# A change to a kernel

A Trainium2 kernel in raw Bass. Each change is traced through the code before it is run; then its result is given, and at the end why.

## The inputs

From the reference program:

~~~python
D_MODEL = 2048
BATCH = 1
SEQ = 256
DEPTH = 1
N_ATT_HEADS = 8
HEAD_DIM = 128
ATT_WIDTH = N_ATT_HEADS * HEAD_DIM
DILATED_PATTERNS = ((128, 1), (512, 4), (2048, 16))
ATT_BLOCK = 128
N_SGU_GROUPS = 8
SGU_WIDTH = 1024
SGU_GROUP_DIM = SGU_WIDTH // N_SGU_GROUPS
SGU_CHUNK = 128
N_BRANCHES = 2
BRANCH_WIDTH = 1024
IN_COLS = 3 * ATT_WIDTH + 2 * SGU_WIDTH + N_BRANCHES * D_MODEL
N_REL_BUCKETS = 32
REL_MAX_DISTANCE = 2048
N_EXPERTS = 16
N_EXPERT_GROUPS = 4
EXPERTS_PER_GROUP = N_EXPERTS // N_EXPERT_GROUPS
TOP_K = 2
D_EXPERT = 1024
DEEPNORM_ALPHA = (2 * DEPTH) ** 0.25
DEEPNORM_BETA = (8 * DEPTH) ** -0.25
LN_EPS = 1e-5
N_MOD = 6
kernel_name = "hybrid_dilated_sgu_grouped_moe_deepnorm"
_drawn_inputs = setup_inputs
def setup_inputs(seed: int = 0) -> dict:
    key = jax.random.key(seed)
    ks = jax.random.split(key, 24)
    nrm = lambda k, shape, s: jax.random.normal(k, shape, jnp.float32) * s
    D, L = D_MODEL, DEPTH
    return {
        'x': nrm(ks[0], (BATCH, SEQ, D), 1.0),
        'c': nrm(ks[1], (BATCH, D), 1.0),
        'rel_bias': nrm(ks[2], (N_REL_BUCKETS, N_ATT_HEADS), 0.5),
        'router_w': nrm(ks[3], (D, N_EXPERTS), D ** -0.5),
        'router_b': nrm(ks[4], (N_EXPERTS,), 0.01),
        'ada_w': nrm(ks[5], (L, D, N_MOD * D), D ** -0.5),
        'ada_b': nrm(ks[6], (L, N_MOD * D), 0.02),
        'w_in': nrm(ks[7], (L, D, IN_COLS), D ** -0.5),
        'sgu_ln_g': 1.0 + nrm(ks[8], (L, SGU_WIDTH), 0.02),
        'sgu_ln_b': nrm(ks[9], (L, SGU_WIDTH), 0.02),
        'sgu_w': nrm(ks[10], (L, N_SGU_GROUPS, SGU_CHUNK, SGU_CHUNK), SGU_CHUNK ** -0.5),
        'sgu_b': 1.0 + nrm(ks[11], (L, N_SGU_GROUPS, SGU_CHUNK), 0.02),
        'w_branch': nrm(ks[12], (L, N_BRANCHES, BRANCH_WIDTH, D), BRANCH_WIDTH ** -0.5),
        'w_out': nrm(ks[13], (L, D, D), DEEPNORM_BETA * D ** -0.5),
        'ln1_g': 1.0 + nrm(ks[14], (L, D), 0.02),
        'ln1_b': nrm(ks[15], (L, D), 0.02),
        'ln2_g': 1.0 + nrm(ks[16], (L, D), 0.02),
        'ln2_b': nrm(ks[17], (L, D), 0.02),
        'exp_w_gate': nrm(ks[18], (L, N_EXPERTS, D, D_EXPERT), D ** -0.5),
        'exp_w_up': nrm(ks[19], (L, N_EXPERTS, D, D_EXPERT), D ** -0.5),
        'exp_w_down': nrm(ks[20], (L, N_EXPERTS, D_EXPERT, D), DEEPNORM_BETA * D_EXPERT ** -0.5),
    }
def setup_inputs(seed=0):
    import zlib
    import numpy as np
    out = dict(_drawn_inputs(seed))
    spreads = {}
    factors = {'router_b': 8.0,
     'sgu_ln_g': 3.626,
     'sgu_ln_b': 8.0,
     'sgu_b': 3.578,
     'ln2_g': 2.903,
     'ln2_b': 2.827}
    for name, (base, spread) in spreads.items():
        noise = np.random.default_rng([zlib.crc32(name.encode()), seed]).standard_normal(out[name].shape)
        drawn = base * np.exp(spread * noise) if base else spread * noise
        out[name] = __import__('jax').numpy.asarray(drawn.astype(out[name].dtype))
    for name, factor in factors.items():
        out[name] = (out[name] * factor).astype(out[name].dtype)
    return out
~~~

## The kernel

This version passes the check below. Parts that the changes do not touch are left out, as marked.

~~~python
from contextlib import ExitStack
import concourse.bass as bass
from concourse import mybir
F32 = mybir.dt.float32
I32 = mybir.dt.int32
ALU = mybir.AluOpType
ACT = mybir.ActivationFunctionType
AX_X = mybir.AxisListType.X
P = 128
D = 2048
T = 256
TT = T // P
KC = D // P
H = 8
G = 8
MOD = 6
NE = 16
NG = 4
F = 1024
PATTERNS = ((128, 1), (512, 4), (2048, 16))
BUCKETS = 32
ALPHA = 2.0 ** 0.25
EPS = 1e-5
QSCALE = float(P) ** -0.5
UW = 512
RING = 3
SLOT = KC * UW
CAP = 64
EXTRA = {1: (64, 32, 2), 2: (96, 32, 3), 3: (128, 64, 4), 4: (192, 64, 7)}
LEVELS = ((1,), (2,), (3, 4))
GRP = 4
TOE = 384
FAR = 1024.0
W_UNITS = ([("q", 0), ("q", 1), ("k", 0), ("k", 1), ("v", 0), ("v", 1), ("u", 0), ("u", 1), ("z", 0), ("z", 1)]
           + [(kind, j) for j in range(4) for kind in ("gate0", "gate1", "branch")]
           + [("out", j) for j in range(4)])
IN_COL = {"q": 0, "k": 1024, "v": 2048, "u": 3072, "z": 4096, "gate0": 5120, "gate1": 7168}
SH1, SC1, G1, SH2, SC2, G2 = range(MOD)
ADA_UNITS = [(m, j) for j in range(4) for m in (SC1, SH1)] + [(m, j) for m in (G1, SC2, SH2, G2) for j in range(4)]
ADA_FIRST = 8
STREAM = [("ada", a) for a in range(ADA_FIRST)]
for _i in range(len(W_UNITS)):
    STREAM.append(("w", _i))
    if ADA_FIRST + _i < len(ADA_UNITS):
        STREAM.append(("ada", ADA_FIRST + _i))
AT = {u: n for n, u in enumerate(STREAM)}
NFRONT = len(STREAM)
NW = len(W_UNITS)
E_UNITS = 6
JOBS = [(i, m) for i, (kind, _) in enumerate(W_UNITS) for m in range(4 if kind == "branch" else 2)]
JOB = {im: n for n, im in enumerate(JOBS)}
def by_dve(n):
    return W_UNITS[JOBS[n][0]][0] in ("branch", "out")
def evictions(n):
    return sum(by_dve(k) == by_dve(n) for k in range(n + 1))
SCHEDULE = []
ADA_ROWS = {(1, 0): range(0, 6), (1, 1): range(6, 12), (0, 0): range(12, KC)}
_att = 0
for _i, (_kind, _j) in enumerate(W_UNITS):
    for _m in range(4 if _kind == "branch" else 2):
        for _h in range(2):
            SCHEDULE.append(("part", _i, _m, _h))
            _a = ADA_FIRST + _i - (_m == 0)
            if (_m, _h) in ADA_ROWS and ADA_FIRST <= _a < len(ADA_UNITS):
                SCHEDULE.append(("adapart", _a, ADA_ROWS[_m, _h]))
            if _i >= 6 and _att < H + 2:
                SCHEDULE.append(("att", _att))
                _att += 1
    if 1 <= _i <= len(ADA_UNITS) - ADA_FIRST:
        SCHEDULE.append(("ada", ADA_FIRST + _i - 1))
    if _i == 9:
        SCHEDULE.append(("norm",))
    if _i == 11:
        SCHEDULE += [("mix", m) for m in range(4)]
def strips(x):
    return P // (CAP if x == 0 else EXTRA[x][1])
def rounds(x):
    return 4 // strips(x)
def pe_count(x, event):
    a = 2 * rounds(x) + 1
    return {"oneT": a, "h0": a + 1, "t0": a + 2, "h1": a + 3, "t1": a + 4, "y0": a + 5, "s0": a + 6, "y1": a + 7,
            "all": a + 8}[event]
def act_count(x, event):
    a = rounds(x) + 1
    return {"oneT": a, "h0": a + 1, "t0": a + 2, "h1": a + 3, "all": a + 4}[event]
def dve_count(x, event):
    a = 2 * rounds(x) + 1
    return {"tokens": a, "h0": a + 1, "h1": a + 2, "y0": a + 3, "s0": a + 4, "y1": a + 5, "all": a + 6}[event]
BANK_JOBS = 4 + 4 * GRP
def program(nc, x_tok_d, x_T_d, c_T_d, rel_bias_d, router_w_d, router_b_d, ada_w_d, ada_b_d, w_in_d,
            sgu_g_d, sgu_b_d, sgu_wT_d, sgu_bias_d, w_branch_d, w_out_d, ln1_g_d, ln1_b_d, ln2_g_d, ln2_b_d,
            w_gate_d, w_up_d, w_down_d, square_d, slots_d, buckets_d, out_d):
    with ExitStack() as ctx:
        def sb(name, cols, dt=F32, parts=P):
            return ctx.enter_context(nc.sbuf_tensor(name, [parts, cols], dt))
        def sem(name):
            return ctx.enter_context(nc.semaphore(name))
        ring = sb("ring", RING * SLOT)
        region_a = sb("region_a", KC * T)
        region_b = sb("region_b", KC * T)
# ... lines 101 to 116 left out
        cond_pad = sb("cond_pad", KC * 32)
# ... lines 118 to 124 left out
        psum = [ctx.enter_context(nc.psum_tensor(f"bank{i}", [P, 512], F32)) for i in range(8)]
        def slot(n):
            return ring[:, (n % RING) * SLOT:(n % RING + 1) * SLOT]
        ident = square[:, 0:P]
        upper = square[:, P:2 * P]
        xmT = region_a[:, :].rearrange("p (k t) -> p k t", t=T)
# ... lines 131 to 168 left out
        ada_row = [ada_rows[:, 0:UW], ada_rows[:, UW:]]
# ... lines 170 to 192 left out
        toe_row = region_f[0:H, 0:TOE]
        buckets = region_f[0:BUCKETS + 1, TOE:2 * TOE]
        rel = sb("rel", H, parts=BUCKETS + 1)
        toe_dram = nc.dram_tensor("toe_dram", (H, P, TOE), F32, kind="Internal")
        loaded = [sem(f"ring_loaded{i}") for i in range(RING)]
        slot_freed = sem("slot_seen_free_by_sp")
        extra_end = {e: sem(f"extra_section_end_{e}") for e in ("pe", "act", "dve")}
        used_ac = sem("first_unit_of_pair_used")
        s_c = sem("c_loaded")
        s_xT = sem("xT_loaded")
        s_const = sem("const_loaded")
        s_rel = sem("rel_loaded")
        s_sguw = sem("sguw_loaded")
# ... lines 206 to 212 left out
        s_out = sem("out_stored")
        s_ones = sem("ones_set")
        s_relone = sem("rel_one_set")
        s_toep = sem("toeplitz_row_summed")
        s_toer = sem("toeplitz_row_ready")
        s_cond = sem("cond_ready")
        ada_mm = sem("ada_multiplied_by_pe")
        ada_acc = sem("ada_acc_ready")
        s_pad = sem("cond_pad_zeroed")
        ada_sum = sem("ada_summed")
        ada_out = sem("ada_taken_dve")
        ada_outa = sem("ada_taken_act")
        s_sc2 = sem("scale2_ready")
        xm_ready = sem("xm_ready")
        causal = sem("gating_causal")
        link_dve = sem("dve_link")
        job_full = sem("job_full")
        act_emptied = sem("job_emptied_act")
        dve_emptied = sem("job_emptied_dve")
        sc_full = sem("scores_full")
        sc_taken = sem("scores_taken")
        s_max = sem("row_max_ready")
        s_exp = sem("exp_ready")
        p_norm = sem("probs_ready")
        pt_full = sem("probsT_full")
        pt_taken = sem("probsT_taken")
        o_full = sem("att_full")
        o_taken = sem("att_taken")
        z_var = sem("gating_var_ready")
# ... lines 242 to 264 left out
        m_full = [sem("bank6_full"), sem("bank7_full")]
        m_taken = [sem("bank6_taken"), sem("bank7_taken")]
        h_full = sem("h_full")
        h_silu = sem("h_silu")
        hid_ready = sem("hid_ready")
        y_full = sem("y_full")
        y_ready = sem("y_ready")
        x_pe = [None] + [sem(f"extra{x}_pe") for x in EXTRA]
        x_act = [None] + [sem(f"extra{x}_act") for x in EXTRA]
        x_dve = [None] + [sem(f"extra{x}_dve") for x in EXTRA]
        out_ready = sem("out_ready")
        block = ctx.enter_context(nc.Block())
        def unit_loaded(eng, n):
            eng.wait_ge(loaded[n % RING], 32 * (n // RING + 1))
        def e_unit_loaded(eng, g, t):
            n = NFRONT + t
            eng.wait_ge(loaded[n % RING], g * (32 * GRP * E_UNITS // RING) + 32 * (n // RING + 1))
        def unit_used(eng, n):
            kind, i = STREAM[n]
            if kind == "w":
                eng.wait_ge(job_full, JOB[i, 3 if W_UNITS[i][0] == "branch" else 1] + 1)
            elif i < ADA_FIRST:
                eng.wait_ge(ada_mm, i + 1)
            else:
                eng.wait_ge(ada_acc, i + 1)
        @block.sync
        def _(sp):
            sp.dma_start(cT[:, :], c_T_d).then_inc(s_c, 16)
            for n, (kind, i) in enumerate(STREAM):
                if n >= RING:
                    unit_used(sp, n - RING)
                if kind == "ada":
                    m, j = ADA_UNITS[i]
                    src, col = ada_w_d, m * D + j * UW
                elif W_UNITS[i][0] == "branch":
                    src, col = w_branch_d, W_UNITS[i][1] * UW
                elif W_UNITS[i][0] == "out":
                    src, col = w_out_d, W_UNITS[i][1] * UW
                else:
                    src, col = w_in_d, IN_COL[W_UNITS[i][0]] + W_UNITS[i][1] * UW
                dst = slot(n).rearrange("p (k n) -> p k n", n=UW)
                for h in range(2):
                    rows = src[h * 1024:(h + 1) * 1024, col:col + UW].rearrange("(k p) n -> p k n", p=P)
                    sp.dma_start(dst[:, 8 * h:8 * h + 8, :], rows).then_inc(loaded[n % RING], 16)
            def load_unit(g, t):
                e, s = g * GRP + t // E_UNITS, t % E_UNITS
                n = NFRONT + t
                for h in range(2):
                    if s < 4:
                        j, half = s // 2, s % 2
                        dst = slot(n).rearrange("p (k u n) -> p k u n", k=8, u=2)[:, :, h, :]
                        src = (w_gate_d, w_up_d)[h][bass.ds(e, 1), half * 1024:(half + 1) * 1024, j * 512:(j + 1) * 512]
                    else:
                        q = s - 4
                        dst = slot(n).rearrange("p (k n) -> p k n", k=8)[:, 4 * h:4 * h + 4, :]
                        src = w_down_d[bass.ds(e, 1), h * 512:(h + 1) * 512, q * 1024:(q + 1) * 1024]
                    sp.dma_start(dst, src.rearrange("o (k p) n -> p (o k) n", p=P)).then_inc(loaded[n % RING], 16)
            def unit_multiplied(g, t):
                ne, s = g * GRP + t // E_UNITS, t % E_UNITS
                done = (used_ac, h_full, used_ac, h_full, y_full, y_full)[s]
                sp.wait_ge(done, ne * 2 + (1, 1, 2, 2, 1, 2)[s])
                sp.sem_inc(slot_freed, 1)
            for t in range(RING):
                unit_used(sp, NFRONT + t - RING)
                load_unit(0, t)
            units = GRP * E_UNITS
# ... lines 331 to 337 left out
            unit_multiplied(NE // GRP - 1, units - RING)
            sp.dma_start(ln2g, ln2_g_d.to_broadcast([P, D])).then_inc(s_ln2, 16)
            sp.dma_start(ln2b, ln2_b_d.to_broadcast([P, D])).then_inc(s_ln2, 16)
            for a in range(TT):
                sp.wait_ge(out_ready, a + 1)
                sp.dma_start(out_d[a * P:(a + 1) * P, :], acc[:, a, :]).then_inc(s_out, 16)
            sp.wait_ge(s_out, 16 * TT)
        @block.gpsimd
        def _(pool):
            pool.memset(eps[:, :], EPS).then_inc(s_ones, 1)
            pool.memset(ones[:, :], 1.0).then_inc(s_ones, 1)
            pool.memset(cond_pad[:, :], 0.0).then_inc(s_pad, 1)
            pool.wait_ge(s_sguw, 16)
            w3 = sgu_wT[:, :].rearrange("p (g t) -> p g t", g=G)
            pool.affine_select(out=w3, in_=w3, compare_op=ALU.is_ge, fill=0.0, base=0,
                               pattern=[[0, G], [1, P]], channel_multiplier=-1).then_inc(causal, 1)
        def sum_bank(x, a, c):
            spare = psum[4] if x == 4 else psum[EXTRA[x][2]]
            four = (psum[6], psum[7], psum[5], spare)
            if strips(x) == 4:
                if a is None:
                    return four[c][:, :].rearrange("p (a n) -> p a n", a=TT)
                return four[c][:, a * 256:(a + 1) * 256]
            return four[2 * a + c][:, :]
        def joined(eng, name, count, extra, total):
            def level(n):
                xs = LEVELS[n]
# ... lines 365 to 378 left out
        def bank_of(x, n):
            return psum[n] if x == 0 else psum[EXTRA[x][2]]
        def expert_pe(pe, mm, g, le, count):
            ne = g * GRP + le
            def tokens(x, k):
                return xe[:, k, le * CAP:(le + 1) * CAP] if x == 0 else xx[x][:, k, :]
            def gate_up(x, j, half):
                w = slot(NFRONT + le * E_UNITS + 2 * j + half).rearrange("p (k u n) -> p k u n", k=8, u=2)
                n, m = P // strips(x), 512 // strips(x)
                for k in range(8):
                    for c in range(strips(x)):
                        last = nc.tensor.matmul(bank_of(x, j)[n * c:n * c + n, 0:2 * m], tokens(x, 8 * half + k),
                                                w[:, k, :, m * c:m * c + m],
                                                start=(half == 0 and k == 0), stop=(half == 1 and k == 7),
                                                tile_position=(0, n * c), skip_group_check=True)
                return last
            def down(x, q, ks):
                w = slot(NFRONT + le * E_UNITS + 4 + q).rearrange("p (k n) -> p k n", k=8)
                n, m = P // strips(x), 1024 // strips(x)
                for k in ks:
                    for c in range(strips(x)):
                        last = nc.tensor.matmul(bank_of(x, q)[n * c:n * c + n, 0:m], hidT[x][:, k, :],
                                                w[:, k, m * c:m * c + m], start=(k == 0), stop=(k == 7),
                                                tile_position=(0, n * c), skip_group_check=True)
                return last
            def turn(src, blocks=2):
                for b in range(blocks):
                    last = nc.tensor.transpose(psum[5][:, b * P:(b + 1) * P], src[:, b * P:(b + 1) * P], ident)
                return last
            def scatter(bank, x, y, c, a):
                n = P // strips(x)
                return nc.tensor.matmul(bank, back[x][n * c:n * c + n, a, :], y[n * c:n * c + n, :],
                                        start=True, stop=True, tile_position=(n * c, 0))
            def extra(sec):
                def run(x):
                    xp, xa, xd = x_pe[x], x_act[x], x_dve[x]
                    R, C = rounds(x), strips(x)
                    n = P // C
                    own = bank_of(x, 0)
                    def p(event):
                        return ne * pe_count(x, "all") + pe_count(x, event)
                    def a_(event):
                        return ne * act_count(x, "all") + act_count(x, event)
                    def d(event):
                        return ne * dve_count(x, "all") + dve_count(x, event)
# ... lines 424 to 475 left out
            def extras(sec):
                joined(pe, "pe", count, extra(sec),
                       (lambda x: pe.sem_inc(x_pe[x], pe_count(x, "all"))) if sec == "F" else None)
# ... lines 479 to 513 left out
            for q in range(2):
                pe.wait_ge(y_ready, ne * 2 + 3 + q)
                for a in range(TT):
                    for c in range(2):
                        pe.wait_ge(m_taken[c], g * BANK_JOBS + 4 * (le + 1) + 1 + 2 * q + a)
                        scatter(psum[6 + c][:, :], 0, ysb[q], c, a).then_inc(m_full[c], 1)
        @block.tensor
        def _(pe):
            def mm(out, lhsT, rhs, start, stop):
                return nc.tensor.matmul(out, lhsT, rhs, start=start, stop=stop)
            def ada_step(a):
                m, j = ADA_UNITS[a]
                b = a - ADA_FIRST
                src = ada_row[a % 2]
                pe.wait_ge(ada_acc, a + 1)
                if 1 <= a <= ADA_FIRST:
                    pe.wait_ge(ada_out, a)
                elif a > ADA_FIRST:
                    pe.wait_ge(ada_outa, b)
                pick = ident[0:MOD * 4, 4 * m + j:4 * m + j + 1]
                if m in (G1, G2):
                    mm(psum[7][:, :], ones[:, :], src, True, False)
                    last = mm(psum[7][:, :], pick.to_broadcast([MOD * 4, P]), ada_bias[0:MOD * 4, :], False, True)
                else:
                    for c in range(4):
                        cols = slice(c * P, (c + 1) * P)
                        mm(psum[7][:, c:c + 1], src[:, cols], ones[:, 0:1], True, False)
                        last = mm(psum[7][:, c:c + 1], ada_bias[0:MOD * 4, cols], pick, False, True)
                last.then_inc(ada_sum, 1)
            def ada_multiply(a):
                n = AT["ada", a]
                unit_loaded(pe, n)
                if a >= 2:
                    pe.wait_ge(ada_acc, a - 1)
                w = slot(n).rearrange("p (k n) -> p k n", n=UW)
                for k in range(KC):
                    c = k % 4
                    last = nc.tensor.matmul(psum[a % 2][32 * c:32 * c + 32, :], cond_pad[:, 32 * k:32 * k + 32],
                                            w[:, k, :], start=(k < 4), stop=(k >= KC - 4), tile_position=(0, 32 * c))
                last.then_inc(ada_mm, 1)
            pe.wait_ge(s_cond, 2)
            ada_multiply(0)
            pe.wait_ge(s_ones, 2)
            pe.wait_ge(s_const, 32)
            for a in range(1, ADA_FIRST):
                ada_multiply(a)
                ada_step(a - 1)
                if a == 4:
                    pe.wait_ge(s_rel, 32)
                    pe.wait_ge(s_relone, 1)
                    mm(psum[4][0:H, 0:TOE], rel[:, :], buckets, True, True).then_inc(s_toep, 1)
            ada_step(ADA_FIRST - 1)
            def part(i, m, h):
                kind, j = W_UNITS[i]
                n, job = AT[("w", i)], JOB[i, m]
                bank = psum[job % 4]
                if m == 0 and h == 0:
                    unit_loaded(pe, n)
                    if i == 0:
                        pe.wait_ge(xm_ready, 4)
                    if i == W_UNITS.index(("branch", 0)):
                        pe.wait_ge(o_taken, H)
                        pe.wait_ge(mix_taken, 4)
                    if kind == "out" and j == 0:
                        pe.wait_ge(mix_ready, KC)
                if h == 0 and job >= 4:
                    pe.wait_ge(dve_emptied if by_dve(job - 4) else act_emptied, evictions(job - 4))
                w = slot(n).rearrange("p (k n) -> p k n", n=UW)
                if kind == "branch":
                    src = attT if h == 0 else uT
                    for k in range(8):
                        last = mm(bank[:, h * T:(h + 1) * T], w[:, 8 * h + k, m * P:(m + 1) * P], src[:, k, :],
                                  k == 0, k == 7)
                elif kind in ("v", "z", "out"):
                    src = mixT if kind == "out" else xmT
                    for k in range(8 * h, 8 * h + 8):
                        last = mm(bank[:, :], src[:, k, m * P:(m + 1) * P], w[:, k, :], k == 0, k == KC - 1)
                else:
                    c = 2 * m + h
                    for k in range(KC):
                        last = mm(bank[:, h * T:(h + 1) * T], w[:, k, c * P:(c + 1) * P], xmT[:, k, :],
                                  k == 0, k == KC - 1)
                if h == 1:
                    last.then_inc(job_full, 1)
            def att(s):
                if s < H:
                    if s == 0:
                        pe.wait_ge(act_emptied, 12)
                    else:
                        pe.wait_ge(sc_taken, s)
                    mm(psum[4][:, 0:P], qT[:, s, 0:P], kT[:, s, 0:P], True, True)
                    mm(psum[4][:, P:3 * P], qT[:, s, P:T], kT[:, s, :], True, True).then_inc(sc_full, 1)
                if 1 <= s <= H:
                    pe.wait_ge(p_norm, s)
                    if s >= 2:
                        pe.wait_ge(pt_taken, s - 1)
                    pr = prob[(s - 1) % 2]
                    for b in range(3):
                        last = nc.tensor.transpose(psum[5][:, b * P:(b + 1) * P], pr[:, b * P:(b + 1) * P], ident)
                    last.then_inc(pt_full, 1)
                if s >= 2:
                    h = s - 2
                    pe.wait_ge(pt_taken, h + 1)
                    if h >= 1:
                        pe.wait_ge(o_taken, h)
                    ptb = pTs[h % 2]
                    mm(psum[6][:, 0:T], v[:, 0, h * P:(h + 1) * P], ptb[:, 0:T], True, False)
                    mm(psum[6][:, P:T], v[:, 1, h * P:(h + 1) * P], ptb[:, T:3 * P], False, True).then_inc(o_full, 1)
            def mix(m):
                a = m // 2
# ... lines 624 to 629 left out
                if m == 3:
                    pe.wait_ge(mix_taken, 1)
                bank = psum[4 + m % 3]
                for q in range(4):
                    grp = 4 * (m % 2) + q
                    out = bank[:, q * P:(q + 1) * P]
                    mm(out, zv[:, a, grp * P:(grp + 1) * P], sgu_wT[:, grp * P:(grp + 1) * P], True, False)
                    last = mm(out, ident[0:G, grp:grp + 1].to_broadcast([G, P]), sgu_bias[:, :], False, True)
# ... lines 638 to 672 left out
            mm(psum[5][:, 2 * NE:3 * NE], ones[:, :], mask[:, 0:NE], True, False)
            mm(psum[5][:, 2 * NE:3 * NE], ones[:, :], mask[:, NE:2 * NE], False, True).then_inc(place_full, 1)
            pe.wait_ge(routed, 1)
            with pe.Fori(0, NE // GRP) as g:
# ... lines 677 to 689 left out
        def expert_act(act, g, le, count):
            ne = g * GRP + le
            def take_turned(x, j):
                C = strips(x)
                out = hidT[x][:, 4 * j:4 * j + 4, :].rearrange("p (c a) s -> p a c s", c=C)
                return act.activation(out, psum[5][:, 0:4 // C * P].rearrange("p (a c s) -> p a c s", a=4 // C, c=C),
                                      ACT.Copy)
            def extra(sec):
                def run(x):
                    xp, xa = x_pe[x], x_act[x]
                    own = bank_of(x, 0)
                    def p(event):
                        return ne * pe_count(x, "all") + pe_count(x, event)
                    def a_(event):
                        return ne * act_count(x, "all") + act_count(x, event)
                    if sec == "A":
                        for q in range(rounds(x)):
                            act.wait_ge(xp, ne * pe_count(x, "all") + 2 * q + 1)
                            act.activation(passing, own[:, :], ACT.Copy).then_inc(xa, 1)
                        act.wait_ge(xp, p("oneT"))
                        act.activation(back[x].rearrange("p a t -> p (a t)"), psum[5][:, 0:2 * P], ACT.Copy)\
# ... lines 711 to 722 left out
            def extras(sec):
                joined(act, "act", count, extra(sec),
                       (lambda x: act.sem_inc(x_act[x], act_count(x, "all"))) if sec == "E" else None)
            act.wait_ge(t_full, ne * 3 + 1)
            act.activation(back[0].rearrange("p a t -> p (a t)"), psum[5][:, 0:2 * P], ACT.Copy)\
               .then_inc(t_taken, 1)
            extras("A")
            for j, (one, two) in enumerate((("B", "C"), ("D", "E"))):
                extras(one)
                act.wait_ge(h_full, ne * 2 + 1 + j)
# ... lines 733 to 737 left out
        def _(act):
            def load(dst, src, s):
                act.dma_start(dst, src).then_inc(s, 16)
            load(rel[0:BUCKETS, :], rel_bias_d, s_rel)
            load(buckets, buckets_d, s_rel)
            load(square[:, :], square_d, s_const)
            load(ada_bias[0:MOD * 4, :], ada_b_d, s_const)
            for i in range(4):
                cols = slice(i * 4 * T, (i + 1) * 4 * T)
                load(region_a[:, cols], x_T_d[:, cols], s_xT)
            act.wait_ge(s_c, 16)
            act.activation(condT[:, :], cT[:, :], ACT.Silu).then_inc(s_cond, 1)
            act.wait_ge(s_pad, 1)
            act.activation(cond_pad[:, :].rearrange("p (k c) -> p k c", c=32)[:, :, 0], cT[:, :], ACT.Silu)\
               .then_inc(s_cond, 1)
            for a in range(ADA_FIRST):
                act.wait_ge(ada_mm, a + 1)
                if a >= 2:
                    act.wait_ge(ada_sum, a - 1)
                act.activation(ada_row[a % 2], psum[a % 2][:, :], ACT.Copy).then_inc(ada_acc, 1)
            act.wait_ge(s_toep, 1)
            act.activation(toe_row, psum[4][0:H, 0:TOE], ACT.Copy).then_inc(s_toer, 1)
            act.wait_ge(s_toer, 1)
            load(toe_dram[:, :, :], toe_row.rearrange("h (o j) -> h o j", o=1).to_broadcast([H, P, TOE]), s_toed)
            load(sgu_wT[:, :], sgu_wT_d, s_sguw)
            load(sgu_g, sgu_g_d.to_broadcast([P, G * P]), s_sgubc)
            load(sgu_b, sgu_b_d.to_broadcast([P, G * P]), s_sgubc)
            load(sgu_bias[:, :], sgu_bias_d, s_sgubc)
            load(slots[:, :], slots_d, s_router)
            load(router_w[:, :].rearrange("p (k e) -> p k e", e=NE), router_w_d.rearrange("(k p) e -> p k e", p=P), s_router)
            load(router_b, router_b_d.to_broadcast([P, NE]), s_router)
            act.wait_ge(s_toed, 16)
            blocks = bass.AP(toe_dram[:, :, :].tensor, P - 1, [[TOE - 1, P], [P * TOE, H], [1, T]])
            load(toep, blocks, s_toe)
            def evict(i, m):
                kind, j = W_UNITS[i]
                job = JOB[i, m]
                act.wait_ge(job_full, job + 1)
                src = psum[job % 4][:, :]
                pair = src.rearrange("p (c t) -> p c t", c=2)
                chunk = 4 * j + 2 * m
                if kind == "q":
                    ins = act.activation(qT[:, chunk:chunk + 2, :], pair, ACT.Copy)
                elif kind == "k":
                    ins = act.activation(kT[:, chunk:chunk + 2, :], pair, ACT.Copy)
                elif kind == "v":
                    ins = act.activation(v[:, m, j * UW:(j + 1) * UW], src, ACT.Copy)
                elif kind == "u":
                    ins = act.activation(uT[:, chunk:chunk + 2, :], pair, ACT.Gelu_apprx_tanh)
                elif kind == "z":
                    ins = act.activation(zv[:, m, j * UW:(j + 1) * UW], src, ACT.Gelu_apprx_tanh)
                else:
                    b = int(kind == "gate1")
                    if j == 0:
                        act.wait_ge(o_full, H)
                    else:
                        act.wait_ge(dve_emptied, 4 * j)
                    ins = act.activation(gates[:, 2 * m:2 * m + 2, b, :], pair, ACT.Sigmoid)
                ins.then_inc(act_emptied, 1)
            def ada_take(a):
                m, j = ADA_UNITS[a]
                act.wait_ge(ada_sum, a + 1)
                if m == G1:
                    ins = act.activation(g1b[:, j * UW:(j + 1) * UW], psum[7][:, :], ACT.Copy)
                elif m == G2:
                    c, q = j % 2, j // 2
                    half = slice(64 * c, 64 * c + 64)
                    act.activation(g2x[half, q * UW:(q + 1) * UW], psum[7][half, :], ACT.Copy)
                    for i in range(2):
                        strip = slice(64 * c + 32 * i, 64 * c + 32 * i + 32)
                        ins = act.activation(g2n[strip, q * 256:(q + 1) * 256], psum[7][strip, i * 256:(i + 1) * 256],
                                             ACT.Copy)
                else:
                    col = (2 if m == SC2 else 3) * KC + 4 * j
                    ins = act.activation(modcol[:, col:col + 4], psum[7][:, 0:4], ACT.Copy)
                ins.then_inc(ada_outa, 1)
            def att(s):
                if s < H:
                    pr = prob[s % 2]
                    act.wait_ge(s_max, s + 1)
                    act.activation(pr[:, 0:P], pr[:, 0:P], ACT.Exp, bias=nmax2[s % 2][:, 0:1],
                                   accum_out=rsum2[s % 2][:, 0:1])
                    act.activation(pr[:, P:3 * P], pr[:, P:3 * P], ACT.Exp, bias=nmax2[s % 2][:, 1:2],
                                   accum_out=rsum2[s % 2][:, 1:2]).then_inc(s_exp, 1)
                if s >= 2:
                    act.wait_ge(o_full, s - 1)
                    act.activation(attT[:, s - 2, :], psum[6][:, 0:T], ACT.Copy).then_inc(o_taken, 1)
            for step in SCHEDULE:
                if step[0] == "part" and step[3] == 1 and not by_dve(JOB[step[1], step[2]]):
                    evict(step[1], step[2])
                elif step[0] == "att":
                    att(step[1])
                elif step[0] == "ada":
                    ada_take(step[1])
                elif step[0] == "norm":
                    act.wait_ge(z_var, 1)
                    act.activation(zrstd, zmv[:, :, 1], ACT.Sqrt, bias=eps[:, :]).then_inc(z_std, 1)
                if step == ("mix", 3):
                    act.wait_ge(sc_taken, H)
                    act.wait_ge(z_ready, 1)
                    load(x1, x_tok_d.rearrange("(a p) d -> p a d", p=P), s_x)
                    act.wait_ge(mix_full, 4)
                    load(ln1g, ln1_g_d.to_broadcast([P, D]), s_ln1)
            act.wait_ge(job_full, JOB[W_UNITS.index(("branch", 3)), 3] + 1)
            load(ln1b, ln1_b_d.to_broadcast([P, D]), s_ln1)
            def roots(first):
                for a in range(TT):
                    act.wait_ge(l_var, first + a + 1)
                    act.activation(lrstd[:, a:a + 1], lmv[:, a, 1:2], ACT.Sqrt, bias=eps[:, :]).then_inc(l_std, 1)
            def modulate(a, m):
                act.wait_ge(xt_full, 4 * a + m + 1)
                for kk in range(4):
                    k = 4 * m + kk
                    ins = act.activation(hmT[:, k, a * P:(a + 1) * P], psum[4 + m][:, kk * P:(kk + 1) * P], ACT.Identity,
                                         scale=modcol[:, 2 * KC + k:2 * KC + k + 1],
                                         bias=modcol[:, 3 * KC + k:3 * KC + k + 1])
                ins.then_inc(xt_taken[0], 1)
            roots(0)
            act.wait_ge(s_sc2, 1)
            for a in range(TT):
                for m in (0, 2):
                    modulate(a, m)
                act.wait_ge(lg_full, a + 1)
                act.activation(lgT[:, a * P:(a + 1) * P], psum[a][0:NE, 0:P], ACT.Copy).then_inc(lg_copied, 1)
            act.wait_ge(lg_sub, 1)
            act.activation(aff, aff, ACT.Exp).then_inc(lg_exp, 1)
            for a in range(TT):
                act.activation(acc[:, a, :], x1[:, a, :], ACT.Copy, scale=ALPHA).then_inc(acc_ready, 1)
            act.wait_ge(routed, 1)
            with act.Fori(0, NE // GRP) as g:
# ... lines 868 to 881 left out
        def _(dve):
            links = [0]
            def link(ins):
                links[0] += 1
                ins.then_inc(link_dve, 1)
                dve.wait_ge(link_dve, links[0])
# ... lines 888 to 890 left out
            def scaled(x, gamma, beta, a, first, done):
                dve.wait_ge(l_std, first + a + 1)
                link(dve.reciprocal(lrstd[:, a:a + 1], lrstd[:, a:a + 1]))
                link(dve.tensor_scalar(x[:, a, :], x[:, a, :], lmv[:, a, 0:1], lrstd[:, a:a + 1],
                                       ALU.subtract, ALU.mult))
                link(dve.tensor_tensor(x[:, a, :], x[:, a, :], gamma, ALU.mult))
                dve.tensor_tensor(x[:, a, :], x[:, a, :], beta, ALU.add).then_inc(done, 1)
            def ada_take(a):
# ... lines 899 to 903 left out
                if m == SH1:
                    dve.wait_ge(ada_out, a + 1)
                    dve.wait_ge(s_xT, 64)
                    for k in range(4 * j, 4 * j + 4):
                        ins = dve.tensor_scalar(xmT[:, k, :], xmT[:, k, :], modcol[:, k:k + 1],
                                                modcol[:, KC + k:KC + k + 1], ALU.mult, ALU.add)
                    ins.then_inc(xm_ready, 1)
            def ada_part(a, ks):
                dst = ada_row[a % 2]
                if ks[0] == 0:
                    unit_loaded(dve, AT["ada", a])
                    if a >= 2:
                        dve.wait_ge(ada_sum, max(a - 1, ADA_FIRST))
                w = slot(AT["ada", a]).rearrange("p (k n) -> p k n", n=UW)
                for k in ks:
# ... lines 919 to 925 left out
                    else:
                        ins.then_inc(ada_acc, 1)
            for a in range(ADA_FIRST):
                ada_take(a)
            def att(s):
                if s < H:
                    pr = prob[s % 2]
                    if s == 0:
                        dve.wait_ge(s_toe, 16)
                    dve.wait_ge(sc_full, s + 1)
                    if s >= 2:
                        dve.wait_ge(pt_full, s - 1)
                    dve.scalar_tensor_tensor(out=pr[:, 0:P], in0=psum[4][:, 0:P], scalar=QSCALE,
                                             in1=toep[:, s, P:T], op0=ALU.mult, op1=ALU.add)
                    ins = dve.scalar_tensor_tensor(out=pr[:, P:3 * P], in0=psum[4][:, P:3 * P], scalar=QSCALE,
                                                   in1=toep[:, s, :], op0=ALU.mult, op1=ALU.add)
                    ins.then_inc(sc_taken, 1)
                    dve.wait_ge(sc_taken, s + 1)
                    dve.tensor_reduce(nmax2[s % 2][:, 0:1], pr[:, 0:P], AX_X, ALU.max, negate=True)
                    dve.tensor_reduce(nmax2[s % 2][:, 1:2], pr[:, P:3 * P], AX_X, ALU.max, negate=True)\
                       .then_inc(s_max, 1)
                if 1 <= s <= H:
                    dve.wait_ge(pt_full, s)
                    if s >= 3:
                        dve.wait_ge(o_full, s - 2)
                    dve.tensor_copy(pTs[(s - 1) % 2], psum[5][:, 0:3 * P]).then_inc(pt_taken, 1)
                if s < H:
                    dve.wait_ge(s_exp, s + 1)
                    link(dve.reciprocal(rinv, rsum2[s % 2]))
                    dve.tensor_scalar(pr[:, 0:P], pr[:, 0:P], rinv[:, 0:1], None, ALU.mult)
                    ins = dve.tensor_scalar(pr[:, P:3 * P], pr[:, P:3 * P], rinv[:, 1:2], None, ALU.mult)
                    ins.then_inc(p_norm, 1)
            def gating_norm():
                dve.wait_ge(act_emptied, 20)
                dve.wait_ge(s_sgubc, 48)
                for a in range(TT):
# ... lines 962 to 979 left out
                    ins = dve.tensor_tensor(zv[:, a, :], zv[:, a, :], sgu_b, ALU.add)
                ins.then_inc(z_ready, 1)
            def gated(m):
                a, half = m // 2, m % 2
                dve.wait_ge(mix_full, m + 1)
                u = uT[:, 4 * half:4 * half + 4, a * P:(a + 1) * P]
                dve.tensor_tensor(u, u, psum[4 + m % 3][:, :].rearrange("p (q t) -> p q t", q=4), ALU.mult)\
                   .then_inc(mix_taken, 1)
            def evict(i, m):
                kind, j = W_UNITS[i]
                job = JOB[i, m]
                dve.wait_ge(job_full, job + 1)
                bank = psum[job % 4][:, :]
                t = tmp[job % 2]
                if kind == "branch":
                    dve.wait_ge(act_emptied, evictions(JOB[i - 1, m // 2]))
                    ins = dve.tensor_tensor(t, bank, gates[:, m, :, :].rearrange("p b t -> p (b t)"), ALU.mult)
                    ins.then_inc(dve_emptied, 1)
                    dve.wait_ge(dve_emptied, evictions(job))
                    dve.tensor_tensor(mixT[:, 4 * j + m, :], t[:, 0:T], t[:, T:2 * T], ALU.add).then_inc(mix_ready, 1)
                else:
                    cols = slice(j * UW, (j + 1) * UW)
                    if j == 0 and m == 0:
                        dve.wait_ge(s_x, 16)
                    dve.tensor_tensor(t, bank, g1b[:, cols], ALU.mult).then_inc(dve_emptied, 1)
                    dve.wait_ge(dve_emptied, evictions(job))
                    link(dve.scalar_tensor_tensor(out=x1[:, m, cols], in0=x1[:, m, cols], scalar=ALPHA, in1=t,
                                                  op0=ALU.mult, op1=ALU.add))
                    ins = dve.bn_stats(lstat[:, m, j, :], x1[:, m, cols])
                    if j == 3:
                        link(ins)
                        if m == 0:
                            dve.wait_ge(s_ln1, 32)
                        dve.bn_aggr(lmv[:, m, :], lstat[:, m, :, :].rearrange("p n s -> p (n s)")).then_inc(l_var, 1)
                        scaled(x1, ln1g, ln1b, m, 0, x1_ready)
            for step in SCHEDULE:
                if step[0] == "part" and step[3] == 1 and by_dve(JOB[step[1], step[2]]):
                    evict(step[1], step[2])
                elif step[0] == "att":
                    att(step[1])
                elif step[0] == "adapart":
                    ada_part(*step[1:])
                elif step[0] == "norm":
                    gating_norm()
                elif step[0] == "mix":
                    gated(step[1])
                elif step == ("ada", len(ADA_UNITS) - 1):
                    dve.wait_ge(ada_outa, len(ADA_UNITS) - ADA_FIRST)
                    dve.tensor_scalar(modcol[:, 2 * KC:3 * KC], modcol[:, 2 * KC:3 * KC], 1.0, None, ALU.add)\
                       .then_inc(s_sc2, 1)
                    dve.memset(cmp_, 0.0)
                    link(dve.memset(gcmp, 0.0))
            def tiles(t, n):
                return t.rearrange("p (a e) -> p a e", e=n)
# ... lines 1034 to 1100 left out
            def slot_no(first, n, copies):
                return slots[:, first:first + n].rearrange("p (o s) -> p o s", o=1).to_broadcast([P, copies, n])
            with dve.Fori(0, NE // GRP) as g:
                def chosen(e, a):
                    return place.rearrange("p (a e) -> p a e", a=TT)[:, a, bass.ds(e, 1)]
                def weight(e, a):
                    return wts.rearrange("p (a e) -> p a e", a=TT)[:, a, bass.ds(e, 1)]
# ... lines 1108 to 1112 left out
                for le in range(GRP):
# ... lines 1114 to 1120 left out
                    def extra(sec):
                        def run(x):
                            xp, xa, xd = x_pe[x], x_act[x], x_dve[x]
                            R, C = rounds(x), strips(x)
                            first, n, _ = EXTRA[x]
                            own = bank_of(x, 0)
                            def p(event):
                                return ne * pe_count(x, "all") + pe_count(x, event)
                            def d(event):
                                return ne * dve_count(x, "all") + dve_count(x, event)
# ... lines 1131 to 1140 left out
                                    def chunks(t):
                                        return t.rearrange("p (c q i) o -> p q i c o", c=C, q=R)[:, q]
                                    def col(m):
                                        cols = modcol[:, m * KC:(m + 1) * KC].rearrange("p (k o) -> p k o", o=1)
                                        return chunks(cols).to_broadcast([P, 4, C, n])
# ... lines 1146 to 1179 left out
                    def extras(sec):
                        joined(dve, "dve", count, extra(sec),
                               (lambda x: dve.sem_inc(x_dve[x], dve_count(x, "all"))) if sec == "F" else None)
                    def add(bank, q, a, c):
                        dst = acc[:, a, q * 1024 + c * 512:q * 1024 + (c + 1) * 512]
                        return dve.tensor_tensor(dst, bank[:, :], dst, ALU.add)
                    def scale(q):
                        dve.wait_ge(y_full, ne * 2 + 1 + q)
                        dve.tensor_tensor(ysb[q], psum[q][:, :], g2x[:, q * UW:(q + 1) * UW], ALU.mult)\
                           .then_inc(y_ready, 1)
# ... lines 1190 to 1214 left out
_OUT = (1, T, D)
def kernel(**inputs):
# ... lines 1217 to 1224 left out
    buckets = np.zeros((BUCKETS + 1, TOE), np.float32)
# ... lines 1226 to 1228 left out
        buckets[BUCKETS, j] = np.log(times) if times else -1e30
# ... lines 1230 to 1258 left out
    args = {k + "_d": nc.dram_tensor("in_" + k, t.shape, F32, kind="ExternalInput").ap() for k, t in arrays.items()}
    out = nc.dram_tensor("out", (T, D), F32, kind="ExternalOutput").ap()
# ... lines 1261 to 1264 left out
~~~

## The check

Each version is built for the chip and then run in the instruction-level simulator with its race detector on. The run must end, and the outputs must be finite and agree with the reference within bounds. A version can fail by a data race, a semaphore race, a deadlock, NaN or inf, wrong values, a read of memory that it has not written, or a refusal by the build. The simulator fills memory that was never written with NaN and refuses most reads of bytes that still belong to an earlier tile.

## Change 1, to the kernel above

~~~diff
--- before.py
+++ after.py
@@ -31,18 +31,21 @@
 GRP = 4
 TOE = 384
 FAR = 1024.0
-W_UNITS = ([("q", 0), ("q", 1), ("k", 0), ("k", 1), ("v", 0), ("v", 1), ("u", 0), ("u", 1), ("z", 0), ("z", 1)]
+W_UNITS = ([("v", 0), ("v", 1), ("z", 0), ("q", 0), ("q", 1), ("k", 0), ("k", 1), ("u", 0), ("u", 1), ("z", 1)]
            + [(kind, j) for j in range(4) for kind in ("gate0", "gate1", "branch")]
            + [("out", j) for j in range(4)])
 IN_COL = {"q": 0, "k": 1024, "v": 2048, "u": 3072, "z": 4096, "gate0": 5120, "gate1": 7168}
 SH1, SC1, G1, SH2, SC2, G2 = range(MOD)
 ADA_UNITS = [(m, j) for j in range(4) for m in (SC1, SH1)] + [(m, j) for m in (G1, SC2, SH2, G2) for j in range(4)]
 ADA_FIRST = 8
-STREAM = [("ada", a) for a in range(ADA_FIRST)]
-for _i in range(len(W_UNITS)):
+BY_ROWS = 3
+STREAM = []
+for _r in range(4):
+    STREAM += [("ada", 2 * _r), ("ada", 2 * _r + 1), ("rows", _r)]
+for _i in range(BY_ROWS, len(W_UNITS)):
     STREAM.append(("w", _i))
-    if ADA_FIRST + _i < len(ADA_UNITS):
-        STREAM.append(("ada", ADA_FIRST + _i))
+    if ADA_FIRST + _i - BY_ROWS < len(ADA_UNITS):
+        STREAM.append(("ada", ADA_FIRST + _i - BY_ROWS))
 AT = {u: n for n, u in enumerate(STREAM)}
 NFRONT = len(STREAM)
 NW = len(W_UNITS)
@@ -51,23 +54,25 @@
 JOB = {im: n for n, im in enumerate(JOBS)}
 def by_dve(n):
     return W_UNITS[JOBS[n][0]][0] in ("branch", "out")
+def job_bank(n):
+    return n if n < 2 * BY_ROWS else n % 4
 def evictions(n):
     return sum(by_dve(k) == by_dve(n) for k in range(n + 1))
 SCHEDULE = []
 ADA_ROWS = {(1, 0): range(0, 6), (1, 1): range(6, 12), (0, 0): range(12, KC)}
 _att = 0
-for _i, (_kind, _j) in enumerate(W_UNITS):
+for _i, (_kind, _j) in list(enumerate(W_UNITS))[BY_ROWS:]:
     for _m in range(4 if _kind == "branch" else 2):
         for _h in range(2):
             SCHEDULE.append(("part", _i, _m, _h))
-            _a = ADA_FIRST + _i - (_m == 0)
+            _a = ADA_FIRST + _i - BY_ROWS - (_m == 0)
             if (_m, _h) in ADA_ROWS and ADA_FIRST <= _a < len(ADA_UNITS):
                 SCHEDULE.append(("adapart", _a, ADA_ROWS[_m, _h]))
-            if _i >= 6 and _att < H + 2:
+            if _i >= 7 and _att < H + 2:
                 SCHEDULE.append(("att", _att))
                 _att += 1
-    if 1 <= _i <= len(ADA_UNITS) - ADA_FIRST:
-        SCHEDULE.append(("ada", ADA_FIRST + _i - 1))
+    if 1 <= _i - BY_ROWS <= len(ADA_UNITS) - ADA_FIRST:
+        SCHEDULE.append(("ada", ADA_FIRST + _i - BY_ROWS - 1))
     if _i == 9:
         SCHEDULE.append(("norm",))
     if _i == 11:
@@ -226,6 +231,7 @@
         xm_ready = sem("xm_ready")
         causal = sem("gating_causal")
         link_dve = sem("dve_link")
+        rows_used = sem("row_block_multiplied")
         job_full = sem("job_full")
         act_emptied = sem("job_emptied_act")
         dve_emptied = sem("job_emptied_dve")
@@ -274,6 +280,9 @@
         x_dve = [None] + [sem(f"extra{x}_dve") for x in EXTRA]
         out_ready = sem("out_ready")
         block = ctx.enter_context(nc.Block())
+        def row_parts(n):
+            return (slot(n)[:, 0:8 * UW].rearrange("p (k n) -> p k n", k=4),
+                    slot(n)[:, 8 * UW:12 * UW].rearrange("p (k n) -> p k n", k=4))
         def unit_loaded(eng, n):
             eng.wait_ge(loaded[n % RING], 32 * (n // RING + 1))
         def e_unit_loaded(eng, g, t):
@@ -283,6 +292,8 @@
             kind, i = STREAM[n]
             if kind == "w":
                 eng.wait_ge(job_full, JOB[i, 3 if W_UNITS[i][0] == "branch" else 1] + 1)
+            elif kind == "rows":
+                eng.wait_ge(rows_used, i + 1)
             elif i < ADA_FIRST:
                 eng.wait_ge(ada_mm, i + 1)
             else:
@@ -293,6 +304,11 @@
             for n, (kind, i) in enumerate(STREAM):
                 if n >= RING:
                     unit_used(sp, n - RING)
+                if kind == "rows":
+                    for dst, kind, width in zip(row_parts(n), ("v", "z"), (2 * UW, UW)):
+                        rows = w_in_d[i * UW:(i + 1) * UW, IN_COL[kind]:IN_COL[kind] + width]
+                        sp.dma_start(dst, rows.rearrange("(k p) n -> p k n", p=P)).then_inc(loaded[n % RING], 16)
+                    continue
                 if kind == "ada":
                     m, j = ADA_UNITS[i]
                     src, col = ada_w_d, m * D + j * UW
@@ -543,34 +559,46 @@
             def ada_multiply(a):
                 n = AT["ada", a]
                 unit_loaded(pe, n)
-                if a >= 2:
-                    pe.wait_ge(ada_acc, a - 1)
+                if a >= 1:
+                    pe.wait_ge(ada_acc, a)
                 w = slot(n).rearrange("p (k n) -> p k n", n=UW)
                 for k in range(KC):
                     c = k % 4
-                    last = nc.tensor.matmul(psum[a % 2][32 * c:32 * c + 32, :], cond_pad[:, 32 * k:32 * k + 32],
+                    last = nc.tensor.matmul(psum[6][32 * c:32 * c + 32, :], cond_pad[:, 32 * k:32 * k + 32],
                                             w[:, k, :], start=(k < 4), stop=(k >= KC - 4), tile_position=(0, 32 * c))
                 last.then_inc(ada_mm, 1)
             pe.wait_ge(s_cond, 2)
-            ada_multiply(0)
-            pe.wait_ge(s_ones, 2)
-            pe.wait_ge(s_const, 32)
-            for a in range(1, ADA_FIRST):
-                ada_multiply(a)
-                ada_step(a - 1)
-                if a == 4:
+            for r in range(4):
+                ada_multiply(2 * r)
+                if r == 0:
+                    pe.wait_ge(s_ones, 2)
+                    pe.wait_ge(s_const, 32)
+                ada_step(2 * r)
+                ada_multiply(2 * r + 1)
+                ada_step(2 * r + 1)
+                if r == 0:
                     pe.wait_ge(s_rel, 32)
                     pe.wait_ge(s_relone, 1)
-                    mm(psum[4][0:H, 0:TOE], rel[:, :], buckets, True, True).then_inc(s_toep, 1)
-            ada_step(ADA_FIRST - 1)
+                    mm(psum[5][0:H, 0:TOE], rel[:, :], buckets, True, True).then_inc(s_toep, 1)
+                    pe.wait_ge(s_toer, 1)
+                unit_loaded(pe, AT["rows", r])
+                pe.wait_ge(xm_ready, r + 1)
+                wv, wz = row_parts(AT["rows", r])
+                for i in range(BY_ROWS):
+                    w = wz if i == 2 else wv[:, :, i * UW:(i + 1) * UW]
+                    for m in range(TT):
+                        for kk in range(4):
+                            last = mm(psum[job_bank(JOB[i, m])][:, :], xmT[:, 4 * r + kk, m * P:(m + 1) * P],
+                                      w[:, kk, :], r + kk == 0, r + kk == 6)
+                        if r == 3:
+                            last.then_inc(job_full, 1)
+                pe.sem_inc(rows_used, 1)
             def part(i, m, h):
                 kind, j = W_UNITS[i]
                 n, job = AT[("w", i)], JOB[i, m]
-                bank = psum[job % 4]
+                bank = psum[job_bank(job)]
                 if m == 0 and h == 0:
                     unit_loaded(pe, n)
-                    if i == 0:
-                        pe.wait_ge(xm_ready, 4)
                     if i == W_UNITS.index(("branch", 0)):
                         pe.wait_ge(o_taken, H)
                         pe.wait_ge(mix_taken, 4)
@@ -598,7 +626,7 @@
             def att(s):
                 if s < H:
                     if s == 0:
-                        pe.wait_ge(act_emptied, 12)
+                        pe.wait_ge(act_emptied, 14)
                     else:
                         pe.wait_ge(sc_taken, s)
                     mm(psum[4][:, 0:P], qT[:, s, 0:P], kT[:, s, 0:P], True, True)
@@ -754,9 +782,10 @@
                 act.wait_ge(ada_mm, a + 1)
                 if a >= 2:
                     act.wait_ge(ada_sum, a - 1)
-                act.activation(ada_row[a % 2], psum[a % 2][:, :], ACT.Copy).then_inc(ada_acc, 1)
-            act.wait_ge(s_toep, 1)
-            act.activation(toe_row, psum[4][0:H, 0:TOE], ACT.Copy).then_inc(s_toer, 1)
+                act.activation(ada_row[a % 2], psum[6][:, :], ACT.Copy).then_inc(ada_acc, 1)
+                if a == 1:
+                    act.wait_ge(s_toep, 1)
+                    act.activation(toe_row, psum[5][0:H, 0:TOE], ACT.Copy).then_inc(s_toer, 1)
             act.wait_ge(s_toer, 1)
             load(toe_dram[:, :, :], toe_row.rearrange("h (o j) -> h o j", o=1).to_broadcast([H, P, TOE]), s_toed)
             load(sgu_wT[:, :], sgu_wT_d, s_sguw)
@@ -773,7 +802,7 @@
                 kind, j = W_UNITS[i]
                 job = JOB[i, m]
                 act.wait_ge(job_full, job + 1)
-                src = psum[job % 4][:, :]
+                src = psum[job_bank(job)][:, :]
                 pair = src.rearrange("p (c t) -> p c t", c=2)
                 chunk = 4 * j + 2 * m
                 if kind == "q":
@@ -822,6 +851,9 @@
                 if s >= 2:
                     act.wait_ge(o_full, s - 1)
                     act.activation(attT[:, s - 2, :], psum[6][:, 0:T], ACT.Copy).then_inc(o_taken, 1)
+            for i in range(BY_ROWS):
+                for m in range(TT):
+                    evict(i, m)
             for step in SCHEDULE:
                 if step[0] == "part" and step[3] == 1 and not by_dve(JOB[step[1], step[2]]):
                     evict(step[1], step[2])
@@ -989,7 +1021,7 @@
                 kind, j = W_UNITS[i]
                 job = JOB[i, m]
                 dve.wait_ge(job_full, job + 1)
-                bank = psum[job % 4][:, :]
+                bank = psum[job_bank(job)][:, :]
                 t = tmp[job % 2]
                 if kind == "branch":
                     dve.wait_ge(act_emptied, evictions(JOB[i - 1, m // 2]))
~~~

### Trace

1. The diff, hunk by hunk.
 - `W_UNITS` is reordered to v0, v1, z0, q0, q1, k0, k1, u0, u1, z1. `STREAM` becomes four triples (ada, ada, rows), then w from index 3.
 - `job_bank` gives jobs 0 to 5 banks 0 to 5. `SCHEDULE` starts at unit 3, its ada indices are shifted by 3, and att starts at unit 7.
 - There is a new semaphore `rows_used`, a new view `row_parts`, and a `rows` case in `unit_used`.
 - SP loads each row block with two DMAs into the ring.
 - PE: ada accumulates in bank 6, the Toeplitz row moves to bank 5, and row blocks are multiplied into banks 0 to 5.
 - att(0) waits for 14 evictions instead of 12.
 - ACT reads bank 6, copies the Toeplitz row after a=1, and evicts jobs 0 to 5 before `SCHEDULE`. Both evict functions use `job_bank`.

2. Stream and ring. n=0,1,2 are ada0, ada1, rows0, and n=9,10,11 are ada6, ada7, rows3. n=12 is w3 and n=13 is ada8. The last ada is ada23, placed after w18. The length is 8+4+23+16 = 51, where it was 50. The ring has 3 slots, so every row block sits in slot 2. Does the changed remainder upset the experts? `n = NFRONT + t` and `32 * (n // RING + 1)` count earlier loads of that slot for any NFRONT, and 24 units add 8 loads per slot per group, or 256. That closes. The last three entries are w23 to w25, which `unit_used` handles.

3. Row DMA shapes. A slot has 16*512 = 8192 columns. The v part takes columns 0 to 4095 as 4 by 1024, and the z part takes 4096 to 6143 as 4 by 512. The source rows are `i * UW` to `(i+1) * UW`, 512 rows as 4 chunks, with columns 2048 to 3071 for v and 4096 to 4607 for z. Two increments of 16 make the 32 that `unit_loaded` expects. The inner `kind` shadows the outer one, but `continue` follows.

4. Ada in a single bank. `ada_multiply(a)` waits `ada_acc >= a`, so ACT has read bank 6 for a-1 before the next write. ACT overwrites `ada_row[a % 2]` after `ada_sum >= a-1`, which is `ada_step(a-2)`. PE writes bank 7 in `ada_step(a)` after `ada_out >= a`. At r=0 the chain is ada_mm 1, ada_acc 1, ada_sum 1, DVE's ada_out 1, ada_mm 2, ada_acc 2, ada_sum 2; nothing waits backwards.

5. Toeplitz. PE writes bank 5 after `ada_step(1)`, and ACT waits `s_toep` after its a=1 copy, which PE's path to `s_toep` needs and gets. PE then waits `s_toer` before job 5 first writes bank 5. `s_relone` has no increment in the printed SP, GpSimd or early ACT code. Lines 888 to 890 of DVE are left out, so its setter is not seen, but nothing printed moves it.

6. Row multiplication. For r=0, kk=0 the start flag is true; for r=3, kk=3 the sum is 6 and stop is true; no other pair gives 0 or 6. Chunk `4 * r + kk` of xmT meets rows 512r+128kk, so the contraction is complete. Six groups are open at once. Would one clear another? The Trainium skill's PSUM page says `first_mm` clears a whole bank on its quadrants, but each job owns a bank, and ada uses bank 6 and bank 7. That closes. xmT: `xm_ready >= r+1` comes from SH1 unit j=r, `ada_take(2r+1)`, whose `ada_sum` is already issued before PE waits, so there is no cycle.

7. Bank reuse afterwards. Job 6 uses bank 2 and waits for job 2's eviction; job 7 uses bank 3 and waits for job 3. Job 8 uses bank 0 and waits for job 4, which is later than job 0 on ACT. Job 10 uses bank 2 and waits for job 6. Banks 4 and 5 are next written in att(0), which waits for 14 evictions: v 4, z0 2, q 4, k 4 make 14, so q, k, v are all there and jobs 4 and 5 are emptied. att ends inside unit 9 (12 parts for 10 steps). The norm's wait for 20 evictions covers all ten units. The mix after unit 11 and `o_taken >= H` before branch 0 at unit 12 stay behind it.

8. Shifted ada parts. Unit 3, m=1 gives a=8 rows 0 to 11; unit 4, m=0 gives a=8 rows 12 to 15; the step ("ada", 8) follows unit 4. The last is a=23 at unit 19, so ("ada", 23) still triggers `s_sc2`. The G1 units 8 to 11 are taken long before unit 22 uses `g1b`.

9. Slot release of a row block. Which increment tells SP that slot 2 may be overwritten? For r=0, 1, 2 no row matmul carries an increment, and the release is the separate line `pe.sem_inc(rows_used, 1)` after the loop. SP at n=5 runs `unit_used(sp, 2)`, which is `eng.wait_ge(rows_used, 1)`, and then starts DMAs into slot 2. n=8, n=11 and n=14 are alike, with values 2, 3 and 4.
 The last reads are z0's matmuls, m=1, kk=0 to 3, whose moving operand is `wz[:, kk, :]` in slot 2, columns 4096 to 6143. The Trainium skill's PSUM page says a sequencer-only increment waits only for earlier instructions to be dispatched, not completed, and that the increment belongs on the matmul itself or on a drain. There is no wait on PE between the last matmul and `sem_inc`.

10. Could something else order these reads before the new DMA? SP's other waits before n=5 are `ada_mm >= 1` and `ada_mm >= 2`, both earlier than the row matmuls. The DMA covers the very columns still being read. At r=3 the last matmul of each job does carry `job_full`, but `unit_used` for rows does not wait on it. So nothing printed closes n=5, n=8, n=11 or n=14. The older `sp.sem_inc(slot_freed, 1)` differs: it follows an SP wait on matmul increments. `pe.sem_inc(x_pe[x], ...)` is passed to `joined`, whose body is left out.

11. Remaining: aliasing of `zv` with other regions is in lines left out, so z0's early eviction cannot be judged. ACT still waits `s_toed` before any eviction, so `toe_row` is safe.

12. Weighing. Arithmetic, banks, counts and waits all close, and no cycle was found. The one open place is the release of slot 2: SP's DMA write against PE's row matmul reads, ordered only by a standalone increment that is not a completion signal. The forecast is a data race on the ring, first at rows 1 overwriting rows 0. The remaining doubt is whether the race detector takes that increment as following the matmuls.

Verdict before the run: it fails with a data race (chance of passing: 30 in 100).

### Result

The version failed with a data race.

~~~text
RaceCondition: Single-core race (core 0)
WRITE(ring) without proper synchronization with prior op READ(ring) which is PE instruction #54, but this WRITE is only synchronized with PE instructions through #49. The current op is SDMA packets on HWDGE queue of SP (qSPDynamicHW) engines 0,1,2,3,4,5,6,7,8,9,10,11,12,13,14,15 (#11 on engine 0).
Prior Instruction I-622 :  PE Matmult out=[dt.float32@bank1_set:[[512, 128], [1, 512]]] in=[dt.float32@ring_set+16384:[[24576, 128], [1, 512]], dt.float32@region_a_set+128:[[4096, 128], [1, 128]]] start_tensor_calc=True stop_tensor_calc=False tile_size=(128, 128) tile_position=(0, 0) 
Current Instruction I-66 :  SP DMACopy wait:S[row_block_multiplied]>=1 out=[dt.float32@ring_set+16384:[[24576, 128], [1024, 4], [1, 1024]]] in=[dt.float32@in_w_in_set+4720640:[[9216, 128], [1179648, 4], [1, 1024]]] queue=qSPDynamicHW mode=Copy oob_is_err=True cce_op=AluOpType.bypass single_packet=False ant_dge_precooked=True  update:S[ring_loaded2]+=16
~~~

## Trying a fix

Step 9 found it. SP's I-66 (rows 1) waits only `row_block_multiplied>=1`; I-622, PE #54, is job 1's first rows-0 matmul, beyond #49. `pe.sem_inc(rows_used, 1)` marks no completion. The final matmul must signal; at r=3 its existing `job_full` can.

~~~diff
--- before.py
+++ after.py
@@ -294,5 +294,8 @@
                 eng.wait_ge(job_full, JOB[i, 3 if W_UNITS[i][0] == "branch" else 1] + 1)
             elif kind == "rows":
-                eng.wait_ge(rows_used, i + 1)
+                if i == 3:
+                    eng.wait_ge(job_full, 2 * BY_ROWS)
+                else:
+                    eng.wait_ge(rows_used, i + 1)
             elif i < ADA_FIRST:
                 eng.wait_ge(ada_mm, i + 1)
@@ -593,5 +596,6 @@
                         if r == 3:
                             last.then_inc(job_full, 1)
-                pe.sem_inc(rows_used, 1)
+                if r < 3:
+                    last.then_inc(rows_used, 1)
             def part(i, m, h):
                 kind, j = W_UNITS[i]
~~~

Rows 0 to 2 release slot 2 on completion of z0's last matmul. Rows 3 uses `job_full >= 6`, reached by job 5's last matmul, before the first scheduled part. PE completes matmuls in order, so all block reads are covered, and neither wait forms a cycle. The remaining risk is a hidden second fault: the early v and z0 evictions may overlap buffers laid out in lines left out. A pass is more likely than not. Chance of passing: 77 in 100.

The patched version passed the check.

The run confirms that the two hunks together clear the race; neither was tested alone, and the patched version was not run on a chip. The patch cures the fault: each block is released by the completion of its last reading matmul, with no order added beyond the missing one and no part of the change given up. The overlap of buffers that the forecast feared rested on lines left out; this run met no such fault. No printed line shows the same slip elsewhere.

## Why change 1 failed

The deciding rule is in the Trainium skill's PSUM page: a sequencer instruction's increment follows dispatch, not completion. Before the change, the increments that released the front's slots to SP, such as `ada_mm` and `job_full`, rode on the instructions that read them last. One increment on the last matmul suffices because the skill's TensorE page has matmuls complete in program order.

A chip could be harmed: a block's 24 matmuls may still be queued when the DMA overwrites their weights (not run).

The trace in hindsight. The forecast was right. Step 9 decided it, and step 10 ruled out SP's earlier waits; both hold. One detail of step 7 is false: att(0) writes only bank 4, and bank 5 is next written by att(1)'s transposes into `psum[5]`. att(1) comes after att(0) on PE, so the step's conclusion stands.

The message settles step 12's doubt: the detector does not take the increment as following the matmuls. Steps 5 and 11 left the setter of `s_relone` and the aliasing of `zv` to unprinted lines. The patched version shows no fault there in the simulator.

To carry over. When a change adds a buffer-release semaphore on TensorE, check that its increment rides on the last reading matmul, on a later matmul or on a drain placed after it, or follows a TensorE wait or drain that covers that matmul; a standalone increment right after the loop, with no such wait or drain before it, marks dispatch only, so a DMA that waits on it can overwrite operands still being read.
